# One layer: differential attention, mLSTM branch, gated mixing, FFN and final norm

A Trainium2 kernel in Tile, and a series of changes to it. Each change is traced through the code, then its result is given.

Weights are cut into pieces that `load` brings in through the Sync queue and `issue` splits into high and low F32R parts in the three-slot tags `raw`, `hi` and `lo`; `mm3` multiplies them in three products into `ps` banks. Each projection is a generator in `chunks`, and `advance` runs its steps between the parts of `attn`, `gates` and `mlstm`, so that TensorE has work while Vector and Scalar finish a softmax or a gate. A Python clock, moved by `tick`, decides when functions given to `later` are emitted, which fixes code order only. Data dependencies and slot releases, tracked per tile, order the engines. The last FFN segment keeps its split weights in `x` and `t` slots and finishes one block of 128 rows at a time.

## The inputs

The reference program's inputs, by name, type and shape:

~~~text
x: float32 [1, 512, 2048]
norm1_w: float32 [1, 2048]
w_in: float32 [1, 2048, 10256]
b_igate: float32 [1, 2, 4]
b_fgate: float32 [1, 2, 4]
b_branch_gate: float32 [1, 4096]
mlstm_norm_w: float32 [1, 1024]
lam_q1: float32 [1, 64]
lam_k1: float32 [1, 64]
lam_q2: float32 [1, 64]
lam_k2: float32 [1, 64]
attn_norm_w: float32 [1, 128]
w_branch_m: float32 [1, 1024, 2048]
w_branch_a: float32 [1, 1024, 2048]
w_out: float32 [1, 2048, 2048]
norm2_w: float32 [1, 2048]
w_ffn_in: float32 [1, 2048, 11264]
w_ffn_out: float32 [1, 5632, 2048]
final_norm_w: float32 [2048]
~~~

## The kernel

This version passes the check below.

~~~python
import math
from contextlib import ExitStack
import numpy as np
import concourse.bacc as bacc
import concourse.bass as bass
import concourse.tile as tile
from concourse import mybir
from concourse.bass_utils import run_bass_kernel_spmd
from concourse.masks import make_identity
F32 = mybir.dt.float32
F32R = mybir.dt.float32r
AF = mybir.ActivationFunctionType
ALU = mybir.AluOpType
AX = mybir.AxisListType
PSUM = bass.MemoryType.PSUM
DRAM = bass.MemoryType.DRAM
P = 128
S = 512
NT = S // P
D = 2048
KD = D // P
DFF = 5632
NFF = DFF // P
NSEG = 11
FPS = NFF // NSEG
AH = 8
ADH = 64
ADV = 128
MH = 4
MDK = 128
MDV = 256
MW = MH * MDV
AW = AH * ADV
EPS = 1e-6
CAP = 15.0
LAM_INIT = 0.8 - 0.6 * math.exp(-0.3 * 0)
O_MQ, O_MK, O_MV, O_MO, O_MG = 0, 512, 1024, 2048, 3072
O_AQ, O_AK, O_AV, O_GT = 3088, 4112, 5136, 6160
def _pack(w, cols, kt):
    w = w[:, cols]
    n = w.shape[0] // (kt * P)
    return np.ascontiguousarray(
        w.reshape(n, kt, P, w.shape[1]).transpose(0, 2, 1, 3).reshape(n, P, kt * w.shape[1]))
def _cols(*spans):
    return np.concatenate([np.arange(a, a + n) for a, n in spans])
def pack_inputs(inp):
    f = {k: np.asarray(v) for k, v in inp.items()}
    w_in = f["w_in"][0]
    a = {}
    x = f["x"][0]
    a["x"] = np.ascontiguousarray(x.reshape(NT, P, D))
    a["xT"] = np.ascontiguousarray(x.T.reshape(KD, P, S))
    def stack(w, spans, kt):
        return np.concatenate([_pack(w, _cols(*s), kt) for s in spans])
    a["w_aqk"] = stack(w_in, [[(O_AQ + h * 128, 128), (O_AK + h * 128, 128)] for h in range(AH)], 4)
    a["w_av"] = stack(w_in, [[(O_AV + p * 256, 256)] for p in range(AH // 2)], 4)
    a["w_mv0"] = stack(w_in, [[(O_MV, 256), (O_MG, 16)]], 4)
    a["w_mv"] = stack(w_in, [[(O_MV + h * 256, 256)] for h in range(1, MH)], 4)
    a["w_mqk"] = stack(w_in, [[(O_MQ + h * 128, 128), (O_MK + h * 128, 128)] for h in range(MH)], 4)
    a["w_mo"] = stack(w_in, [[(O_MO + h * 256, 256)] for h in range(MH)], 4)
    a["w_gm"] = stack(w_in, [[(O_GT + c * 256, 256)] for c in range(8)], 4)
    a["w_ga"] = stack(w_in, [[(O_GT + D + c * 256, 256)] for c in range(8)], 4)
    a["w_bm"] = stack(f["w_branch_m"][0], [[(c * 256, 256)] for c in range(8)], 4)
    a["w_ba"] = stack(f["w_branch_a"][0], [[(c * 256, 256)] for c in range(8)], 4)
    a["w_out"] = stack(f["w_out"][0], [[(c * 512, 512)] for c in range(4)], 2)
    a["w_ffi"] = stack(f["w_ffn_in"][0], [[(j * P, P), (DFF + j * P, P)] for j in range(NFF)], 4)
    wo = f["w_ffn_out"][0].reshape(NSEG, FPS // 2, 2, P, 4, 512)
    a["w_ffo"] = np.ascontiguousarray(
        wo.transpose(0, 4, 1, 3, 2, 5).reshape(NSEG * 4 * (FPS // 2), P, 1024))
    def col(v, n):
        return np.ascontiguousarray(v.reshape(n, P).T)
    a["n1w"] = col(f["norm1_w"][0], KD)
    a["n2w"] = col(f["norm2_w"][0], KD)
    a["bbr"] = col(f["b_branch_gate"][0], 2 * KD)
    a["mnw"] = col(f["mlstm_norm_w"][0], MW // P)
    a["anw"] = col(f["attn_norm_w"][0], 1)
    a["fnw"] = np.ascontiguousarray(f["final_norm_w"].reshape(1, D))
    gb = np.stack([f["b_igate"][0], f["b_fgate"][0]], axis=1)
    a["gbias"] = np.ascontiguousarray(gb.reshape(1, 16))
    a["lam"] = np.concatenate(
        [f[n][0] for n in ("lam_q1", "lam_k1", "lam_q2", "lam_k2")]).reshape(1, 256)
    inv = np.float32(10000.0) ** (-np.arange(0, ADH, 2, dtype=np.float32) / np.float32(ADH))
    ang = np.arange(S, dtype=np.float32)[:, None] * inv[None, :].astype(np.float32)
    c, s = np.cos(ang).T.astype(np.float32), np.sin(ang).T.astype(np.float32)
    a["cosr"] = np.ascontiguousarray(np.concatenate([c, c, c, c]))
    a["sinr"] = np.ascontiguousarray(np.concatenate([-s, s, -s, s]))
    return a
def build(ctx, tc, a, out):
    nc = tc.nc
    V, A, G, T = nc.vector, nc.scalar, nc.gpsimd, nc.tensor
    const = ctx.enter_context(tc.tile_pool(name="const", bufs=1))
    small = ctx.enter_context(tc.tile_pool(name="small", bufs=4))
    wpool = ctx.enter_context(tc.tile_pool(name="wpool", bufs=3))
    xpool = ctx.enter_context(tc.tile_pool(name="xpool", bufs=32))
    tpool = ctx.enter_context(tc.tile_pool(name="tpool", bufs=39))
    ppool = ctx.enter_context(tc.tile_pool(name="ppool", bufs=4))
    pspool = ctx.enter_context(tc.tile_pool(name="pspool", bufs=8, space=PSUM))
    dpool = ctx.enter_context(tc.tile_pool(name="dpool", bufs=1, space=DRAM))
    def ps(name):
        return pspool.tile([P, 512], F32, tag="ps", name=name)
    def t_(name, dt=F32, shape=(P, 512)):
        return tpool.tile(list(shape), dt, tag="t", name=name)
    def x_(name, dt=F32):
        return xpool.tile([P, 512], dt, tag="x", name=name)
    def sm(name, n, tag=None, bufs=None):
        return small.tile([P, n], F32, tag=tag or name, name=name, bufs=bufs)
    PAIRS = ((0, 0), (0, 1), (1, 0))
    def mm3(dst, lhs, rhs, first, last, skip=False):
        for i, (l, r) in enumerate(PAIRS):
            T.matmul(dst, lhs[l], rhs[r], start=first and i == 0, stop=last and i == 2,
                     skip_group_check=skip)
    def split(src, hi, lo):
        A.copy(hi, src)
        V.tensor_tensor(lo, src, hi.bitcast(F32), ALU.subtract)
    chunks, pieces, raws, ready = [], [], [], []
    AHEAD = 2
    n2 = FPS // 2
    def chunk(name, srcs, kt, cols, body):
        first = len(pieces)
        pieces.extend((f"{name}_{i}", s_, kt, cols) for i, s_ in enumerate(srcs))
        chunks.append((name, body(name, iter(range(first, first + len(srcs))))))
    def load(n):
        while len(raws) <= min(n, len(pieces) - 1):
            name, src, kt, cols = pieces[len(raws)]
            raw = wpool.tile([P, kt * cols], F32, tag="raw", name=f"raw_{name}")
            nc.sync.dma_start(raw, src)
            raws.append(raw)
    def issue(n):
        load(n)
        while len(ready) <= min(n, len(pieces) - 1):
            name, src, kt, cols = pieces[len(ready)]
            raw = raws[len(ready)]
            raws[len(ready)] = None
            if name.startswith(LAST):
                ready.append(hold(raw, name))
                continue
            hi = wpool.tile([P, kt * cols], F32R, tag="hi", name=f"whi_{name}")
            lo = wpool.tile([P, kt * cols], F32R, tag="lo", name=f"wlo_{name}")
            split(raw, hi, lo)
            ready.append(tuple(w.rearrange("p (k c) -> p k c", k=kt) for w in (hi, lo)))
    LAST = f"fo{NSEG - 1}_"
    def hold(raw, name):
        w = [], []
        for k in range(2):
            al = x_ if int(name.split("_")[-1]) < 2 * n2 else t_
            hh, ll = al(f"h_{name}_{k}", F32R), al(f"l_{name}_{k}", F32R)
            split(raw[:, k * 512:(k + 1) * 512], hh, ll)
            w[0].append(hh)
            w[1].append(ll)
        return w
    def take(it):
        n = next(it)
        issue(n + (AHEAD if n < len(pieces) - 12 else 12))
        w = ready[n]
        ready[n] = None
        return w
    done, tasks, clock = set(), [], [0]
    def later(ns, fn):
        tasks.append((clock[0] + ns, fn))
        tasks.sort(key=lambda t: t[0])
    def tick(ns):
        clock[0] += ns
        while tasks and tasks[0][0] <= clock[0]:
            tasks.pop(0)[1]()
    def advance(ns):
        while ns > 0 and chunks:
            name, body = chunks[0]
            step = next(body, None)
            if step is None:
                chunks.pop(0)
                done.add(name)
            else:
                ns -= step
                tick(step)
    def until(ready_):
        while not ready_():
            advance(1)
    def upto(name):
        while name not in done:
            advance(1)
    MM = 216
    def proj_a(name, it, act, nk, post, mid=None):
        blk = [ps(f"{name}_b{b}") for b in range(2)]
        for g in range(nk // 4):
            w = take(it)
            for k in range(4):
                kk = g * 4 + k
                for b in range(2):
                    sl = slice(b * P, (b + 1) * P)
                    mm3(blk[b], [w[0][:, k, sl], w[1][:, k, sl]], act[kk], kk == 0, kk == nk - 1)
                yield 6 * MM
            if mid:
                mid(g)
        post(blk)
    def proj_b(name, it, mg, post):
        if mg:
            banks = [ps(f"{name}_p{t}") for t in range(NT)]
            view = [banks[t][:, :272] for t in range(NT)]
        else:
            banks = [ps(f"{name}_p{t}") for t in range(2)]
            view = [banks[t // 2][:, (t % 2) * 256:(t % 2) * 256 + 256] for t in range(NT)]
        for g in range(4):
            w = take(it)
            for k in range(4):
                kk = g * 4 + k
                for t in range(NT):
                    sl = slice(t * P, (t + 1) * P)
                    mm3(view[t], [xs[kk][0][:, sl], xs[kk][1][:, sl]], [w[0][:, k], w[1][:, k]],
                        kk == 0 and (mg or t % 2 == 0), kk == KD - 1, skip=not mg)
                yield 6 * MM
        post(view)
    def proj_n(name, it, act, nk, post, mid=None):
        acc = [ps(f"{name}_{t}") for t in range(NT)]
        for g in range(nk // 2):
            w = take(it)
            for k in range(2):
                kk = g * 2 + k
                for t in range(NT):
                    sl = slice(t * P, (t + 1) * P)
                    mm3(acc[t], [act[kk][0][:, sl], act[kk][1][:, sl]], [w[0][:, k], w[1][:, k]],
                        kk == 0, kk == nk - 1)
                yield 12 * MM
            if mid:
                mid(g)
        post(acc)
    ident = const.tile([P, P], F32, name="ident")
    make_identity(nc, ident)
    ones = const.tile([P, P], F32, name="ones")
    G.memset(ones, 1.0)
    zero = const.tile([P, P], F32, name="zero")
    G.memset(zero, 0.0)
    mhalf = const.tile([P, 16], F32, name="mhalf")
    G.memset(mhalf, -0.5)
    maskf = const.tile([P, P], F32, name="maskf")
    maskb = const.tile([P, P], F32, name="maskb")
    G.affine_select(out=maskf, in_=zero, pattern=[[1, P]], base=0, channel_multiplier=-1,
                    compare_op=ALU.is_ge, fill=-1e30)
    G.affine_select(out=maskb, in_=zero, pattern=[[-1, P]], base=0, channel_multiplier=1,
                    compare_op=ALU.is_ge, fill=-1e30)
    def cload(name, n, bcast=False):
        t = const.tile([P, n], F32, name=f"c_{name}")
        G.dma_start(t, a[name].broadcast_to([P, n]) if bcast else a[name])
        return t
    def pow_rstd(dst, ss, n, width):
        m = sm("pw_in", 16)
        V.tensor_scalar(m[:, :width], ss, 1.0 / n, EPS, ALU.mult, ALU.add)
        G.tensor_tensor(dst, m[:, :width], mhalf[:, :width], ALU.pow)
    def bc_rows(cols, name):
        p = ps(name)
        for t in range(NT):
            dg = small.tile([P, P], F32, tag="diag", name=f"{name}_d{t}", bufs=2)
            V.tensor_scalar(dg, ident, cols[:, t:t + 1], None, ALU.mult)
            T.matmul(p[:, t * P:(t + 1) * P], ones, dg, start=True, stop=True)
        return p
    xs, q, vals, sig, mqk, mval, has, hms = [], {}, {}, {}, {}, {}, [], []
    mixs, h2s, fg = [], [None] * KD, {}
    rstd1 = const.tile([P, NT], F32, name="rstd1")
    env = {}
    def rope(p, name, scale, key):
        t = t_(f"{name}_t")
        A.copy(t, p)
        sw = t_(f"{name}_sw")
        for c in range(2):
            b = c * 64
            G.dma_start(sw[b:b + 32], t[b + 32:b + 64])
            G.dma_start(sw[b + 32:b + 64], t[b:b + 32])
        def rest():
            V.tensor_tensor(t, t, env["cosr"], ALU.mult)
            V.tensor_tensor(sw, sw, env["sinr"], ALU.mult)
            V.tensor_tensor(t, t, sw, ALU.add)
            hc = [t_(f"{name}_h{c}", F32R) for c in range(2)]
            l = t_(f"{name}_l", F32R)
            for c in range(2):
                own, oth = slice(c * 64, c * 64 + 64), slice(64 - c * 64, 128 - c * 64)
                scaled_split(t[own], scale, hc[c][own], l[own])
                G.dma_start(hc[c][oth], l[own] if key[1] == 0 else hc[c][own])
            later(5000, lambda: q.__setitem__(key, (hc, l)))
        later(14000 if key[0] == 0 else 9000, rest)
    def qk_chunk(h):
        def post(b):
            rope(b[0], f"q{h}", ADH ** -0.5, (h, 0))
            rope(b[1], f"k{h}", 1.0, (h, 1))
        chunk(f"aqk{h}", [a["w_aqk"][h * 4 + i] for i in range(4)], 4, 256,
              lambda n, it: proj_a(n, it, xs, KD, post))
    def scaled_split(src, scale, hi, lo):
        A.activation(hi, src, AF.Copy, scale=scale)
        V.scalar_tensor_tensor(lo, src, scale, hi.bitcast(F32), ALU.mult, ALU.subtract)
    def v_chunk(p):
        def post(view):
            h = [t_(f"av{p}_h{i}", F32R) for i in range(2)]
            l = [t_(f"av{p}_l{i}", F32R) for i in range(2)]
            for t in range(NT):
                sl = slice((t % 2) * 256, (t % 2) * 256 + 256)
                scaled_split(view[t], rstd1[:, t:t + 1], h[t // 2][:, sl], l[t // 2][:, sl])
            vals[p] = (h, l)
        chunk(f"av{p}", [a["w_av"][p * 4 + i] for i in range(4)], 4, 256,
              lambda n, it: proj_b(n, it, False, post))
    def sig_chunk(key, w, c, bias=None, off=0):
        def post(b):
            for i in range(2):
                t = t_(f"{key}{c}_t{i}")
                V.tensor_tensor(t, b[i], env["rbc"], ALU.mult)
                if bias is None:
                    A.activation(t, t, AF.Sigmoid)
                else:
                    A.activation(t, t, AF.Sigmoid, bias=bias[:, off + 2 * c + i:off + 2 * c + i + 1])
                sig[key, 2 * c + i] = t
        chunk(f"{key}{c}", [a[w][c * 4 + i] for i in range(4)], 4, 256,
              lambda n, it: proj_a(n, it, xs, KD, post))
    def ba_chunk(c):
        def post(b):
            for i in range(2):
                k = 2 * c + i
                s_ = sig.pop(("ga", k))
                V.tensor_tensor(s_, b[i], s_, ALU.mult)
                G.dma_start(env["mixa"][k], s_)
        chunk(f"ba{c}", [a["w_ba"][c * 2 + i] for i in range(2)], 4, 256,
              lambda n, it: proj_a(n, it, has, AW // P, post))
    def bm_chunk(c):
        def post(b):
            for i in range(2):
                k = 2 * c + i
                ma = t_(f"mixa{k}")
                G.dma_start(ma, env["mixa"][k])
                s_ = sig.pop(("gm", k))
                V.tensor_tensor(s_, b[i], s_, ALU.mult)
                V.tensor_tensor(ma, ma, s_, ALU.add)
                hh, ll = x_(f"mixh{k}", F32R), x_(f"mixl{k}", F32R)
                split(ma, hh, ll)
                mixs.append((hh, ll))
        chunk(f"bm{c}", [a["w_bm"][c * 2 + i] for i in range(2)], 4, 256,
              lambda n, it: proj_a(n, it, hms, MW // P, post))
    def mqk_chunk(h):
        def post(b):
            r = []
            for i, sc in ((0, 1.0), (1, MDK ** -0.5)):
                t = t_(f"mqk{h}_t{i}")
                V.scalar_tensor_tensor(t, b[i], sc, env["rbc"], ALU.mult, ALU.mult)
                hh, ll = t_(f"mqk{h}_h{i}", F32R), t_(f"mqk{h}_l{i}", F32R)
                split(t, hh, ll)
                r.append((hh, ll))
            mqk[h] = r
        chunk(f"mqk{h}", [a["w_mqk"][h * 4 + i] for i in range(4)], 4, 256,
              lambda n, it: proj_a(n, it, xs, KD, post))
    def mv_chunk(h):
        def post(view):
            vh = ppool.tile([P, NT, 258], F32R, tag="p", name=f"mvh{h}")
            vl = ppool.tile([P, NT, 258], F32R, tag="p", name=f"mvl{h}")
            if h == 0:
                gate_inputs(view)
            V.tensor_copy(vh[:, :, 256:258], ones[:, 0:8].rearrange("p (t c) -> p t c", c=2))
            V.tensor_copy(vl[:, :, 256:258], zero[:, 0:8].rearrange("p (t c) -> p t c", c=2))
            for t in range(NT):
                scaled_split(view[t][:, :256], rstd1[:, t:t + 1], vh[:, t, 0:256], vl[:, t, 0:256])
            mval[h] = (vh, vl)
        if h == 0:
            chunk("mv0", [a["w_mv0"][i] for i in range(4)], 4, 272,
                  lambda n, it: proj_b(n, it, True, post))
        else:
            chunk(f"mv{h}", [a["w_mv"][(h - 1) * 4 + i] for i in range(4)], 4, 256,
                  lambda n, it: proj_b(n, it, False, post))
    x1 = [[None] * 4 for _ in range(NT)]
    ss2p = sm("ss2p", 16, bufs=1)
    def x1_turn(c):
        for kk in range(c * 4, c * 4 + 4):
            tp = ps(f"x1T{kk}")
            for t in range(NT):
                T.transpose(tp[:, t * P:(t + 1) * P],
                            x1[t][c][:, (kk % 4) * P:(kk % 4 + 1) * P], ident)
            al = t_ if kk < KD // 2 else x_
            hh, ll = al(f"h2h{kk}", F32R), al(f"h2l{kk}", F32R)
            scaled_split(tp, n2w[:, kk:kk + 1], hh, ll)
            h2s[kk] = (hh, ll)
    def wo_chunk(c):
        def mid(g):
            if g == 0:
                for t in range(NT):
                    x1[t][c] = t_(f"x1_{t}_{c}")
                    G.dma_start(x1[t][c], a["x"][t][:, c * 512:(c + 1) * 512])
            if g == 2 and 0 <= c - 1 < 2:
                x1_turn(c - 1)
        def post(acc):
            for t in range(NT):
                V.tensor_tensor(x1[t][c], acc[t], x1[t][c], ALU.add)
                j = t_(f"x1j{t}_{c}")
                A.activation(j, x1[t][c], AF.Square, accum_out=ss2p[:, t * 4 + c:t * 4 + c + 1])
            if c == 3:
                x1_turn(2)
                x1_turn(3)
        chunk(f"wo{c}", [a["w_out"][c * 8 + i] for i in range(8)], 2, 512,
              lambda n, it: proj_n(n, it, mixs, KD, post, mid))
    def rstd2():
        ss2 = sm("ss4", NT, bufs=2)
        V.tensor_reduce(ss2, ss2p.rearrange("p (t c) -> p t c", c=4), AX.X, ALU.add)
        r = sm("rstd2", NT, bufs=1)
        pow_rstd(r, ss2, D, NT)
        env["rbc2"] = t_("rbc2")
        V.tensor_copy(env["rbc2"], bc_rows(r, "rbc2p"))
    def fi_chunk(j):
        def mid(g):
            if j == 0 and g == 0:
                rstd2()
        def post(b):
            g = t_(f"fg{j}")
            V.tensor_tensor(g, b[0], env["rbc2"], ALU.mult)
            sg = t_(f"fs{j}")
            A.activation(sg, g, AF.Sigmoid)
            u = t_(f"fu{j}")
            V.tensor_tensor(u, b[1], env["rbc2"], ALU.mult)
            V.tensor_tensor(u, u, g, ALU.mult)
            V.tensor_tensor(u, u, sg, ALU.mult)
            hh, ll = x_(f"fgh{j}", F32R), x_(f"fgl{j}", F32R)
            split(u, hh, ll)
            fg[j] = (hh, ll)
        chunk(f"fi{j}", [a["w_ffi"][j * 4 + i] for i in range(4)], 4, 256,
              lambda n, it: proj_a(n, it, h2s, KD, post, mid))
    ss3p = sm("ss3p", 16, bufs=1)
    class Seg:
        def __init__(self, s):
            self.s = s
        def __getitem__(self, k):
            return fg[self.s * FPS + k]
    def fo_chunk(s, c):
        def post(acc):
            for t in range(NT):
                V.tensor_tensor(x1[t][c], acc[t], x1[t][c], ALU.add)
        chunk(f"fo{s}_{c}", [a["w_ffo"][(s * 4 + c) * n2 + i] for i in range(n2)], 2, 512,
              lambda n, it: proj_n(n, it, Seg(s), FPS, post))
    def last_chunk():
        s = NSEG - 1
        def body(name, it):
            g = Seg(s)
            w = [[take(it) for _ in range(n2)] for c in range(4)]
            fnw = [t_(f"fnw{c}") for c in range(4)]
            for c in range(4):
                G.dma_start(fnw[c], a["fnw"][:, c * 512:(c + 1) * 512].broadcast_to([P, 512]))
            for t in range(NT):
                sl = slice(t * P, (t + 1) * P)
                xt = x1[t]
                for c in range(4):
                    acc = ps(f"{name}{c}_{t}")
                    for k in range(FPS):
                        wk = w[c][k // 2]
                        mm3(acc, [g[k][0][:, sl], g[k][1][:, sl]],
                            [wk[0][k % 2], wk[1][k % 2]], k == 0, k == FPS - 1)
                    V.tensor_tensor(xt[c], acc, xt[c], ALU.add)
                    j = t_(f"x2j{t}_{c}")
                    A.activation(j, xt[c], AF.Square, accum_out=ss3p[:, t * 4 + c:t * 4 + c + 1])
                    if c < 3:
                        V.tensor_tensor(xt[c], xt[c], fnw[c], ALU.mult)
                    yield 12 * MM
                ss = sm("ss1", 1)
                V.tensor_reduce(ss, ss3p[:, t * 4:t * 4 + 4], AX.X, ALU.add)
                r = sm("rstd3", 1)
                pow_rstd(r, ss, D, 1)
                for c in range(4):
                    if c == 3:
                        V.scalar_tensor_tensor(xt[c], xt[c], r, fnw[c], ALU.mult, ALU.mult)
                    elif c == 2:
                        V.tensor_scalar(xt[c], xt[c], r, None, ALU.mult)
                    else:
                        A.activation(xt[c], xt[c], AF.Copy, scale=r)
                    (nc.sync if c % 2 else nc.scalar).dma_start(
                        out[t][:, c * 512:(c + 1) * 512], xt[c])
        chunk(LAST, [a["w_ffo"][s * 4 * n2 + i] for i in range(4 * n2)], 2, 512, body)
    def attn(h):
        qh = q.pop((h, 0))[0]
        kh, kl = q.pop((h, 1))
        vp = vals[h // 2]
        hp = ps(f"ha{h}")
        pT = {}
        pr = {}
        def scores(qt):
            sl = slice(qt * P, (qt + 1) * P)
            nm, lsum, pc = sm("nm", 2), sm("lsum", 2), []
            for c in range(2):
                cs = slice(c * 64, c * 64 + 64)
                sc = ps(f"s{h}_{qt}_{c}")
                T.matmul(sc, qh[c][:, sl], kh[c], start=True, stop=False)
                T.matmul(sc, qh[c][cs, sl], kl[cs], start=False, stop=True)
                V.tensor_reduce(nm[:, c:c + 1], sc, AX.X, ALU.max, negate=True)
                e = t_(f"e{h}_{qt}_{c}")
                A.activation(e, sc, AF.Exp, bias=nm[:, c:c + 1], accum_out=lsum[:, c:c + 1])
                pc.append(e)
            tick(4 * MM)
            r = sm("rl", 2)
            V.reciprocal(r, lsum)
            V.tensor_scalar(r[:, 1:2], r[:, 1:2], nlam, None, ALU.mult)
            V.tensor_scalar(pc[1], pc[1], r[:, 1:2], None, ALU.mult)
            V.scalar_tensor_tensor(pc[0], pc[0], r[:, 0:1], pc[1], ALU.mult, ALU.add)
            pr[qt] = pc[0]
        def turn(qt):
            if qt % 2 == 0:
                pT[qt // 2] = [ppool.tile([P, NT, 256], F32R, tag="p", name=f"pT{n}{h}_{qt}")
                               for n in "hl"]
            tp = ps(f"tp{h}_{qt}")
            src = pr.pop(qt)
            for kt in range(NT):
                T.transpose(tp[:, kt * P:(kt + 1) * P], src[:, kt * P:(kt + 1) * P], ident)
            sl = slice((qt % 2) * P, (qt % 2 + 1) * P)
            th, tl = pT[qt // 2]
            split(tp.rearrange("p (k q) -> p k q", k=NT), th[:, :, sl], tl[:, :, sl])
        def values(pair):
            th, tl = pT.pop(pair)
            for kt in range(NT):
                o = (kt % 2) * 256 + (h % 2) * P
                mm3(hp[:, pair * 256:(pair + 1) * 256],
                    [vp[0][kt // 2][:, o:o + P], vp[1][kt // 2][:, o:o + P]],
                    [th[:, kt], tl[:, kt]], kt == 0, kt == NT - 1)
        scores(0)
        advance(FILL)
        turn(0)
        scores(1)
        advance(FILL)
        turn(1)
        scores(2)
        values(0)
        advance(FILL)
        turn(2)
        scores(3)
        advance(FILL)
        turn(3)
        advance(1500)
        values(1)
        hr = t_(f"hr{h}")
        A.copy(hr, hp)
        sq = t_(f"hsq{h}")
        V.tensor_tensor(sq, hr, hr, ALU.mult)
        def norm1():
            st = ps(f"hss{h}")
            for t in range(NT):
                T.matmul(st[:, t:t + 1], sq[:, t * P:(t + 1) * P], ones[:, 0:1],
                         start=True, stop=True)
            rs = sm("hrs", NT)
            pow_rstd(rs, st[:, :NT], ADV, NT)
            def norm2():
                o = t_(f"hn{h}")
                V.scalar_tensor_tensor(o, bc_rows(rs, f"hbc{h}"), anw8, hr, ALU.mult, ALU.mult)
                ha.append(o)
            later(2600, norm2)
        later(2600, norm1)
    gnat = const.tile([P, 64], F32, name="gnat")
    negm_d = dpool.tile([8, S], F32, name="negm_d")
    def gate_inputs(view):
        g = sm("g_z", 64, bufs=1)
        for t in range(NT):
            V.scalar_tensor_tensor(g[:, t * 16:(t + 1) * 16], view[t][:, 256:272],
                                   rstd1[:, t:t + 1], gbias, ALU.mult, ALU.add)
        env["g"] = g
    def gates():
        g = env["g"]
        A.activation(g, g, AF.Tanh, scale=1.0 / CAP)
        u = sm("g_u", 64, bufs=1)
        V.tensor_scalar(u, g, CAP, None, ALU.mult)
        ug = u.rearrange("p (t d y h) -> p t d y h", t=NT, d=2, y=2)
        ab = sm("g_ab", 64, bufs=1)
        V.scalar_tensor_tensor(ab, u, -1.0, u, ALU.mult, ALU.max)
        e = sm("g_e", 64, bufs=1)
        A.activation(e, ab, AF.Exp, scale=-1.0)
        z = sm("g_zz", 64, bufs=1)
        V.tensor_scalar(z, e, 2.0, None, ALU.add)
        V.reciprocal(z, z)
        V.tensor_tensor(z, e, z, ALU.mult)
        z2 = sm("g_z2", 64, bufs=1)
        V.tensor_tensor(z2, z, z, ALU.mult)
        pl = sm("g_pl", 64, bufs=1)
        V.tensor_scalar(pl, z2, 1.0 / 17.0, 1.0 / 15.0, ALU.mult, ALU.add)
        for c in (13, 11, 9, 7, 5, 3, 1):
            V.tensor_tensor(pl, pl, z2, ALU.mult)
            V.tensor_scalar(pl, pl, 1.0 / c, None, ALU.add)
        V.scalar_tensor_tensor(pl, pl, 2.0, z, ALU.mult, ALU.mult)
        V.tensor_scalar(ab, u, 0.0, None, ALU.min)
        V.tensor_tensor(pl, ab, pl, ALU.subtract)
        plg = pl.rearrange("p (t d y h) -> p t d y h", t=NT, d=2, y=2)
        advance(8000)
        rr = []
        for d in range(2):
            for y in range(2):
                src = plg if y else ug
                tp = ps(f"gt{d}{y}")
                for t in range(NT):
                    T.transpose(tp[0:4, t * P:(t + 1) * P], src[:, t, d, y, :], ident)
                r = t_(f"grow{d}{y}", shape=(4, 512))
                V.tensor_copy(r, tp[0:4])
                rr.append(r)
        on = t_("gone", shape=(4, 512))
        V.memset(on, 1.0)
        zr = t_("gzero", shape=(4, 512))
        V.memset(zr, 0.0)
        nat = []
        for d in range(2):
            ir, fr = rr[2 * d:2 * d + 2]
            st = 1 if d == 0 else -1
            b = t_(f"gb{d}", shape=(4, 512))
            V.tensor_tensor_scan(b[:, ::st], on, fr[:, ::st], 0.0, ALU.mult, ALU.add)
            V.tensor_tensor(ir, ir, b, ALU.subtract)
            m = t_(f"gm{d}", shape=(4, 512))
            V.tensor_tensor_scan(m[:, ::st], ir[:, ::st], zr, 0.0, ALU.max, ALU.max)
            V.tensor_tensor(b, b, m, ALU.add)
            V.tensor_scalar(b, b, -1.0, 87.0, ALU.mult, ALU.min)
            em = t_(f"ge{d}", shape=(4, 512))
            A.activation(em, b, AF.Exp)
            V.tensor_scalar(m, m, -1.0, None, ALU.mult)
            G.dma_start(negm_d[d * 4:d * 4 + 4], m)
            nat.append((ir, em))
        advance(16000)
        gn = ps("gnat_p")
        for d in range(2):
            for t in range(NT):
                for i, src in enumerate(nat[d]):
                    o = (i * 2 + d) * 16 + t * 4
                    T.transpose(gn[:, o:o + 4], src[:, t * P:(t + 1) * P], ident[0:4, 0:4])
        V.tensor_copy(gnat, gn[:, :64])
    def acol(d, h, t):
        o = d * 16 + t * 4 + h
        return gnat[:, o:o + 1]
    def ecol(d, h, t):
        o = 32 + d * 16 + t * 4 + h
        return gnat[:, o:o + 1]
    def mlstm(h):
        (qh, ql), (kh, kl) = mqk.pop(h)
        v = mval.pop(h)
        mo = [sig.pop(("mo", 2 * h + b)) for b in range(2)]
        nm = []
        for d in range(2):
            m = t_(f"nM{h}_{d}")
            G.dma_start(m, negm_d[d * 4 + h:d * 4 + h + 1, :].broadcast_to([P, S]))
            nm.append(m)
        parts = [[], []]
        for i in range(NT):
            sl = slice(i * P, (i + 1) * P)
            ws = []
            for d in range(2):
                md = sm("md", P, bufs=2)
                V.tensor_tensor(md, nm[d][:, sl], maskf if d == 0 else maskb, ALU.min)
                w = t_(f"mw{h}_{i}_{d}")
                ac = acol(d, h, i)
                A.activation(w[:, sl], md, AF.Exp, bias=ac)
                rest = slice((i + 1) * P, S) if d == 0 else slice(0, i * P)
                if rest.stop > rest.start:
                    A.activation(w[:, rest], nm[d][:, rest], AF.Exp, bias=ac)
                ws.append(w)
            sp = ps(f"ms{h}_{i}")
            mm3(sp, [kh[:, sl], kl[:, sl]], [qh, ql], True, True)
            for d in range(2):
                w = ws[d]
                full = slice(i * P, S) if d == 0 else slice(0, (i + 1) * P)
                V.tensor_tensor(w[:, full], sp[:, full], w[:, full], ALU.mult)
                hh, ll = t_(f"mah{h}_{i}_{d}", F32R), t_(f"mal{h}_{i}_{d}", F32R)
                split(w[:, full], hh[:, full], ll[:, full])
                parts[d].append((hh, ll))
            advance(3900)
        ss = sm("mss", NT)
        hs = []
        for j in range(NT):
            sl = slice(j * P, (j + 1) * P)
            res = []
            for d in range(2):
                pn = ps(f"mn{h}_{j}_{d}")
                rng = range(0, j + 1) if d == 0 else range(j, NT)
                for i in rng:
                    hh, ll = parts[d][i]
                    mm3(pn[:, :258], [hh[:, sl], ll[:, sl]], [v[0][:, i], v[1][:, i]],
                        i == rng[0], i == rng[-1])
                dn = sm("mdn", 1)
                V.tensor_scalar(dn, pn[:, 256:257], -1.0, None, ALU.mult)
                V.scalar_tensor_tensor(dn, pn[:, 256:257], ecol(d, h, j), dn, ALU.max, ALU.max)
                V.reciprocal(dn, dn)
                res.append((pn, dn))
            hf = t_(f"mh{h}_{j}", shape=(P, MDV))
            A.activation(hf, res[0][0][:, :256], AF.Copy, scale=res[0][1])
            V.scalar_tensor_tensor(hf, res[1][0][:, :256], res[1][1], hf, ALU.mult, ALU.add)
            jk = t_(f"mjk{h}_{j}", shape=(P, MDV))
            A.activation(jk, hf, AF.Square, accum_out=ss[:, j:j + 1])
            hs.append(hf)
            advance(1300)
        rs = sm("mrs", NT)
        pow_rstd(rs, ss, MDV, NT)
        for j in range(NT):
            A.activation(hs[j], hs[j], AF.Copy, scale=rs[:, j:j + 1])
        advance(5200)
        tp = [ps(f"mtp{h}_{b}") for b in range(2)]
        for j in range(NT):
            for b in range(2):
                T.transpose(tp[b][:, j * P:(j + 1) * P], hs[j][:, b * P:(b + 1) * P], ident)
        for b in range(2):
            o = t_(f"hm{h}_{b}")
            V.scalar_tensor_tensor(o, tp[b], mnw[:, h * 2 + b:h * 2 + b + 1], mo[b],
                                   ALU.mult, ALU.mult)
            hm.append(o)
    for c in ("aqk0", "av0", "aqk1", "aqk2", "av1", "aqk3", "aqk4", "av2", "aqk5", "aqk6", "av3",
              "aqk7"):
        (qk_chunk if c[1] == "q" else v_chunk)(int(c[-1]))
    mv_chunk(0)
    mqk_chunk(0)
    n1w = const.tile([P, KD], F32, name="c_n1w")
    nc.sync.dma_start(n1w, a["n1w"])
    xraw = []
    for k in range(KD):
        raw = t_(f"xraw{k}")
        nc.sync.dma_start(raw, a["xT"][k])
        xraw.append(raw)
        if k in (0, 3, 7):
            load(k // 3)
    for k in range(KD):
        raw = xraw[k]
        h, l = x_(f"xh{k}", F32R), x_(f"xl{k}", F32R)
        scaled_split(raw, n1w[:, k:k + 1], h, l)
        xs.append((h, l))
        if k in (0, 3, 7):
            issue(k // 3)
    for k in range(KD):
        raw = xraw[k]
        A.activation(raw, raw, AF.Square)
        if k > 1:
            (G if k % 2 else V).tensor_tensor(xraw[k % 2], xraw[k % 2], raw, ALU.add)
    n2w = cload("n2w", KD)
    bbr = cload("bbr", 2 * KD)
    mnw = cload("mnw", MW // P)
    anw = cload("anw", 1)
    gbias = cload("gbias", 16, True)
    lamv = cload("lam", 256, True)
    anw8 = const.tile([P, 1], F32, name="anw8")
    V.tensor_scalar(anw8, anw, 1.0 - LAM_INIT, None, ALU.mult)
    lam = const.tile([P, 2], F32, name="lam")
    nlam = const.tile([P, 1], F32, name="nlam")
    pr = sm("lampr", 128, bufs=1)
    V.tensor_tensor(pr[:, :64], lamv[:, 0:64], lamv[:, 64:128], ALU.mult)
    V.tensor_tensor(pr[:, 64:], lamv[:, 128:192], lamv[:, 192:256], ALU.mult)
    s2 = sm("lams", 2, bufs=1)
    V.tensor_reduce(s2, pr.rearrange("p (a b) -> p a b", a=2), AX.X, ALU.add)
    A.activation(lam, s2, AF.Exp)
    V.scalar_tensor_tensor(nlam, lam[:, 1:2], -LAM_INIT, lam[:, 0:1], ALU.add, ALU.subtract)
    upto("aqk0")
    advance(7 * 6 * MM)
    st = ps("xss")
    for t in range(NT):
        for i in range(2):
            T.matmul(st[:, t:t + 1], xraw[i][:, t * P:(t + 1) * P], ones[:, 0:1],
                     start=i == 0, stop=i == 1)
    pow_rstd(rstd1, st[:, :NT], D, NT)
    env["rbc"] = t_("rbc")
    V.tensor_copy(env["rbc"], bc_rows(rstd1, "rbcp"))
    for n in ("cosr", "sinr"):
        env[n] = t_(n)
        G.dma_start(env[n], a[n])
        V.tensor_tensor(env[n], env[n], env["rbc"], ALU.mult)
    upto("aqk1")
    FILL = 5600
    ha = []
    for h in range(AH):
        upto(f"av{h // 2}")
        until(lambda: (h, 1) in q)
        if h == 6:
            sig_chunk("ga", "w_ga", 0, bbr, KD)
        attn(h)
    until(lambda: len(ha) == AH)
    upto("mqk0")
    for c in range(8):
        if c:
            sig_chunk("ga", "w_ga", c, bbr, KD)
        ba_chunk(c)
    for h in range(MH):
        sig_chunk("mo", "w_mo", h)
        if h + 1 < MH:
            mqk_chunk(h + 1)
            mv_chunk(h + 1)
    for c in range(8):
        sig_chunk("gm", "w_gm", c, bbr, 0)
    for c in range(8):
        bm_chunk(c)
    for c in range(4):
        wo_chunk(c)
    for s in range(NSEG + 1):
        if s < NSEG:
            for j in range(s * FPS, (s + 1) * FPS):
                fi_chunk(j)
        if 0 < s < NSEG:
            for c in range(4):
                fo_chunk(s - 1, c)
    last_chunk()
    env["mixa"] = dpool.tile([KD, P, S], F32, name="mixa_d")
    for h in range(AH):
        hh, ll = t_(f"hah{h}", F32R), t_(f"hal{h}", F32R)
        split(ha[h], hh, ll)
        has.append((hh, ll))
    upto("ga0")
    gates()
    upto("ba7")
    hm = []
    for h in range(MH):
        upto(f"mo{h}")
        mlstm(h)
    for k in range(MW // P):
        hh, ll = t_(f"hmh{k}", F32R), t_(f"hml{k}", F32R)
        split(hm[k], hh, ll)
        hms.append((hh, ll))
    while chunks:
        advance(1)
def kernel(**inputs):
    arrays = pack_inputs(inputs)
    nc = bacc.Bacc("TRN2", target_bir_lowering=False, num_devices=1)
    a = {n: nc.dram_tensor(f"in_{n}", v.shape, mybir.dt.from_np(v.dtype), kind="ExternalInput").ap()
         for n, v in arrays.items()}
    out = nc.dram_tensor("out", (NT, P, D), F32, kind="ExternalOutput").ap()
    with tile.TileContext(nc) as tc:
        with ExitStack() as ctx:
            build(ctx, tc, a, out)
    r = run_bass_kernel_spmd(nc, [{f"in_{n}": v for n, v in arrays.items()}], core_ids=[0])
    return r.results[0]["out"].reshape(1, S, D)
~~~

## The check

Each version is built for the chip and then run in the instruction-level simulator with its race detector on. The run must end, and the outputs must be finite and agree with the reference within bounds. A version can fail by a data race (a PSUM bank conflict among them), a semaphore race, a deadlock, NaN or inf, wrong values, a read of memory that it has not written, or a refusal by the build. The simulator fills memory that was never written with NaN and refuses most reads of bytes that still belong to an earlier tile. Tile gives a tile its slot at its first write; tiles of one tag take their slots in the order in which the code first writes them, while other ready work may be reordered; a deadlock over slots is found when the kernel is built.

## Change 1, to the kernel above

~~~diff
--- before.py
+++ after.py
@@ -87,7 +87,18 @@
     return a
 def build(ctx, tc, a, out):
     nc = tc.nc
+    class Ord:
+        def __init__(self, e):
+            self.e = e
+        def __getattr__(self, n):
+            f = getattr(self.e, n)
+            def g(*x, **k):
+                r = f(*x, **k)
+                tc.keep_in_program_order(r)
+                return r
+            return g
     V, A, G, T = nc.vector, nc.scalar, nc.gpsimd, nc.tensor
+    A = Ord(A)
     const = ctx.enter_context(tc.tile_pool(name="const", bufs=1))
     small = ctx.enter_context(tc.tile_pool(name="small", bufs=4))
     wpool = ctx.enter_context(tc.tile_pool(name="wpool", bufs=3))
@@ -117,8 +128,13 @@
     n2 = FPS // 2
     def chunk(name, srcs, kt, cols, body):
         first = len(pieces)
-        pieces.extend((f"{name}_{i}", s_, kt, cols) for i, s_ in enumerate(srcs))
-        chunks.append((name, body(name, iter(range(first, first + len(srcs))))))
+        for i, s_ in enumerate(srcs):
+            if pieces and (first or i):
+                pieces.append((f"{name}_{i}", s_, kt, cols))
+            else:
+                pieces.extend((f"{name}_{i}{k}", s_[:, k * cols:(k + 1) * cols], 1, cols)
+                              for k in range(kt))
+        chunks.append((name, body(name, iter(range(first, len(pieces))))))
     def load(n):
         while len(raws) <= min(n, len(pieces) - 1):
             name, src, kt, cols = pieces[len(raws)]
@@ -150,7 +166,8 @@
         return w
     def take(it):
         n = next(it)
-        issue(n + (AHEAD if n < len(pieces) - 12 else 12))
+        held = len(pieces) - 8 * n2 // 2
+        issue(n + AHEAD if n + AHEAD < held - 1 else len(pieces))
         w = ready[n]
         ready[n] = None
         return w
@@ -181,16 +198,18 @@
     MM = 216
     def proj_a(name, it, act, nk, post, mid=None):
         blk = [ps(f"{name}_b{b}") for b in range(2)]
-        for g in range(nk // 4):
+        kk = g = 0
+        while kk < nk:
             w = take(it)
-            for k in range(4):
-                kk = g * 4 + k
+            for k in range(w[0].shape[1]):
                 for b in range(2):
                     sl = slice(b * P, (b + 1) * P)
                     mm3(blk[b], [w[0][:, k, sl], w[1][:, k, sl]], act[kk], kk == 0, kk == nk - 1)
+                kk += 1
                 yield 6 * MM
             if mid:
                 mid(g)
+            g += 1
         post(blk)
     def proj_b(name, it, mg, post):
         if mg:
@@ -526,19 +545,24 @@
         A.copy(hr, hp)
         sq = t_(f"hsq{h}")
         V.tensor_tensor(sq, hr, hr, ALU.mult)
-        def norm1():
+        def norm():
             st = ps(f"hss{h}")
-            for t in range(NT):
-                T.matmul(st[:, t:t + 1], sq[:, t * P:(t + 1) * P], ones[:, 0:1],
-                         start=True, stop=True)
+            T.matmul(st[0:1], ones[:, 0:1], sq, start=True, stop=True)
+            row = t_(f"hrow{h}", shape=(1, S))
+            A.copy(row, st[0:1])
+            sp = sm("hsp", NT)
+            G.dma_start(sp, row.rearrange("o (p j) -> o p j", j=NT))
             rs = sm("hrs", NT)
-            pow_rstd(rs, st[:, :NT], ADV, NT)
-            def norm2():
-                o = t_(f"hn{h}")
-                V.scalar_tensor_tensor(o, bc_rows(rs, f"hbc{h}"), anw8, hr, ALU.mult, ALU.mult)
-                ha.append(o)
-            later(2600, norm2)
-        later(2600, norm1)
+            pow_rstd(rs, sp, ADV, NT)
+            rd = dpool.tile([1, S], F32, name=f"hrs_d{h}")
+            G.dma_start(rd.rearrange("o (p j) -> (o p) j", j=NT), rs)
+            bc = t_(f"hbc{h}")
+            G.dma_start(bc, rd.broadcast_to([P, S]))
+            def rest():
+                V.scalar_tensor_tensor(hr, hr, anw8, bc, ALU.mult, ALU.mult)
+                ha.append(hr)
+            later(13000, rest)
+        later(4000, norm)
     gnat = const.tile([P, 64], F32, name="gnat")
     negm_d = dpool.tile([8, S], F32, name="negm_d")
     def gate_inputs(view):
@@ -696,19 +720,21 @@
     n1w = const.tile([P, KD], F32, name="c_n1w")
     nc.sync.dma_start(n1w, a["n1w"])
     xraw = []
+    def xload():
+        k = len(xraw)
+        if k < KD:
+            xraw.append(t_(f"xraw{k}"))
+            nc.sync.dma_start(xraw[k], a["xT"][k])
+    for k in range(5):
+        xload()
+        if k < 3:
+            load(k)
     for k in range(KD):
-        raw = t_(f"xraw{k}")
-        nc.sync.dma_start(raw, a["xT"][k])
-        xraw.append(raw)
-        if k in (0, 3, 7):
-            load(k // 3)
-    for k in range(KD):
-        raw = xraw[k]
         h, l = x_(f"xh{k}", F32R), x_(f"xl{k}", F32R)
-        scaled_split(raw, n1w[:, k:k + 1], h, l)
+        scaled_split(xraw[k], n1w[:, k:k + 1], h, l)
         xs.append((h, l))
-        if k in (0, 3, 7):
-            issue(k // 3)
+        xload()
+        advance(1)
     for k in range(KD):
         raw = xraw[k]
         A.activation(raw, raw, AF.Square)
~~~

The change keeps the Scalar engine's instructions in program order, splits the first weight piece, alters the prefetch in `take`, starts `aqk0` while `xT` still loads, and computes the head norm through a DRAM row. Two things are to be checked: whether every in-order `A.copy` that `issue` emits can get its `hi` slot without later Scalar work, and whether queued chunks outlast the delay before `rest` appends to `ha`.

The first piece becomes four, so 59 pieces are queued while the first heads run: `aqk7` is 47..50, `mv0` 51..54, `mqk0` 55..58. `held` is 51, so at n = 48 the test `n + AHEAD < held - 1` is 50 < 50, and `issue(len(pieces))` emits the Scalar copies up to `mqk0_3`. Heads start at chunk step 49 and spend 22 steps each, so this `take`, step 181, lies in `attn(5)`; `ga0` joins only at `h == 6`.

Matmuls of `aqk7` free `hi` slots until `mv0_0`, `mv0_1` and `mv0_2` hold all three. The copy for `mv0_3` needs `mv0_0`'s matmuls. Those first write `mv0_p0` at step 193, and tag `ps` puts `tp6_0` of `attn(6)` before it. `tp6_0` transposes probabilities from an `AF.Exp` that Scalar order keeps behind the `mv0_3` copy. The circle is closed.

After eight heads, step 225 of 240, 15 steps of 1296 remain. The delay 4000 takes 4 and 13000 takes 11, so `rest` would append; the `hi` wait already stops the build.

Verdict: it deadlocks.

Result: the version deadlocked.

~~~text
DeadlockException: Deadlock detected!
Tile whi_mv0_3_3303 (needed by I-3305, InstTensorCopy from kernel.py::96) is waiting for a slot of tag 'hi' of pool 'wpool' (bufs=3); all of that tag's slots are held by whi_mv0_0_3291, whi_mv0_1_3295, whi_mv0_2_3299.
Tile raw_mqk0_2_3283 (needed by I-3284, InstDMACopy from kernel.py::142) is waiting for a slot of tag 'raw' of pool 'wpool' (bufs=3); all of that tag's slots are held by raw_mqk0_0_3279, raw_mqk0_1_3281, raw_mv0_3_3277.
If the tiles on a line above must be live at the same time, raise bufs= for their tag or give some of them another tag.
  line 832, in kernel: with tile.TileContext(nc) as tc:
~~~

## Change 2, to the kernel above

~~~diff
--- before.py
+++ after.py
@@ -150,7 +150,8 @@
         return w
     def take(it):
         n = next(it)
-        issue(n + (AHEAD if n < len(pieces) - 12 else 12))
+        n_last = pieces[-1][0].startswith(LAST) * 4 * n2
+        issue(len(pieces) if n_last and n + AHEAD >= len(pieces) - n_last - 1 else n + AHEAD)
         w = ready[n]
         ready[n] = None
         return w
~~~

The change makes `take` prefetch `AHEAD` pieces everywhere, except that it issues all remaining pieces near the last chunk once that chunk is queued. Two things are to be checked: whether the `x` and `t` slots can hold every tile that `hold` writes when `issue(len(pieces))` first runs, and whether each piece is in `ready` before its `take` returns while the queue does not yet end in `LAST`.

The queue ends with the 4 * 2 = 8 pieces of "fo10_", after two pieces each of `fo9_0` to `fo9_3`. `n + AHEAD >= len(pieces) - n_last - 1` first holds at n = len(pieces) - 11, piece `fo9_2_1`. Every `fi` chunk stands earlier in the code, so the last reads of `h2s` and `rbc2` are already emitted. `hold` writes four tiles per piece, 16 by `x_` and 16 by `t_`. In `x`, `fg` of segments 9 and 10 keeps 2 * 4 * 2 = 16, and 16 + 16 fills exactly 32 slots. In `t`, `x1` keeps 16, so 32 of 39 are taken and 7 remain for four `fnw` tiles and the `x2j` tiles. All slots come free through earlier code.

Until `last_chunk()` is queued, `n_last` is 0 and the call is `issue(n + AHEAD)`. Piece n is queued, so min(n + 2, len(pieces) - 1) is no less than n, and the loop appends in index order until `ready[n]` exists. Pieces n, n + 1 and n + 2 use three `hi` and three `lo` slots; n - 1's matmuls, emitted earlier, free the third.

Verdict: it passes the check.

Result: the version passed the check.

## Change 3, to the kernel above

~~~diff
--- before.py
+++ after.py
@@ -262,8 +262,8 @@
         sw = t_(f"{name}_sw")
         for c in range(2):
             b = c * 64
-            G.dma_start(sw[b:b + 32], t[b + 32:b + 64])
-            G.dma_start(sw[b + 32:b + 64], t[b:b + 32])
+            nc.scalar.dma_start(sw[b:b + 32], t[b + 32:b + 64])
+            nc.scalar.dma_start(sw[b + 32:b + 64], t[b:b + 32])
         def rest():
             V.tensor_tensor(t, t, env["cosr"], ALU.mult)
             V.tensor_tensor(sw, sw, env["sinr"], ALU.mult)
~~~

The change issues the four half-swap copies from `t` into `sw` in `rope` on the Scalar queue instead of the GpSimd queue. Two things are to be checked: whether these DMAs, waiting on the Scalar queue for `t` or for a slot for `sw`, never block Scalar work that must come first, and whether the multiply of `sw` in `rest` waits for all four copies to land.

`A.copy(t, p)` stands just before the four DMAs and needs the projection's matmuls into `p` and a slot of tag `t`. The Trainium skill, "DMA: Bandwidth & Descriptors", says a DMA's semaphore wait sits on the issuing sequencer; here the awaited copy needs no later Scalar work. `sw` is still first written right after `t`, so the order within tag `t` is unchanged. At the fullest `rope`, `aqk4` during `attn(2)`, there are `rbc`, `cosr`, `sinr` (3), `av1` (4), two `hn`, five tiles each of heads 2 and 3, at most two `e`, and four new ones: no more than 25 of 39. Scalar instructions are not pinned to program order here either, so no slot wait closes a circle.

The four copies write partitions 0:32, 32:64, 64:96 and 96:128 of `sw`. `V.tensor_tensor(sw, sw, env["sinr"], ALU.mult)` reads all 128, so it depends on each copy and waits for each one's completion. The in-place multiply of `t` likewise follows the copies that read it. The delay given to `later` carries none of this. Both sides are F32, a plain transfer that the Scalar queue may issue.

Verdict: it passes the check.

Result: the version passed the check.

## Change 4, to the kernel above

~~~diff
--- before.py
+++ after.py
@@ -87,7 +87,18 @@
     return a
 def build(ctx, tc, a, out):
     nc = tc.nc
+    class Ord:
+        def __init__(self, e):
+            self.e = e
+        def __getattr__(self, n):
+            f = getattr(self.e, n)
+            def g(*x, **k):
+                r = f(*x, **k)
+                tc.keep_in_program_order(r)
+                return r
+            return g
     V, A, G, T = nc.vector, nc.scalar, nc.gpsimd, nc.tensor
+    A = Ord(A)
     const = ctx.enter_context(tc.tile_pool(name="const", bufs=1))
     small = ctx.enter_context(tc.tile_pool(name="small", bufs=4))
     wpool = ctx.enter_context(tc.tile_pool(name="wpool", bufs=3))
@@ -150,7 +161,8 @@
         return w
     def take(it):
         n = next(it)
-        issue(n + (AHEAD if n < len(pieces) - 12 else 12))
+        held = len(pieces) - 8 * n2 // 2
+        issue(n + AHEAD if n + AHEAD < held - 1 else len(pieces))
         w = ready[n]
         ready[n] = None
         return w
@@ -181,16 +193,18 @@
     MM = 216
     def proj_a(name, it, act, nk, post, mid=None):
         blk = [ps(f"{name}_b{b}") for b in range(2)]
-        for g in range(nk // 4):
+        kk = g = 0
+        while kk < nk:
             w = take(it)
-            for k in range(4):
-                kk = g * 4 + k
+            for k in range(w[0].shape[1]):
                 for b in range(2):
                     sl = slice(b * P, (b + 1) * P)
                     mm3(blk[b], [w[0][:, k, sl], w[1][:, k, sl]], act[kk], kk == 0, kk == nk - 1)
+                kk += 1
                 yield 6 * MM
             if mid:
                 mid(g)
+            g += 1
         post(blk)
     def proj_b(name, it, mg, post):
         if mg:
@@ -526,19 +540,24 @@
         A.copy(hr, hp)
         sq = t_(f"hsq{h}")
         V.tensor_tensor(sq, hr, hr, ALU.mult)
-        def norm1():
+        def norm():
             st = ps(f"hss{h}")
-            for t in range(NT):
-                T.matmul(st[:, t:t + 1], sq[:, t * P:(t + 1) * P], ones[:, 0:1],
-                         start=True, stop=True)
+            T.matmul(st[0:1], ones[:, 0:1], sq, start=True, stop=True)
+            row = t_(f"hrow{h}", shape=(1, S))
+            A.copy(row, st[0:1])
+            sp = sm("hsp", NT)
+            G.dma_start(sp, row.rearrange("o (p j) -> o p j", j=NT))
             rs = sm("hrs", NT)
-            pow_rstd(rs, st[:, :NT], ADV, NT)
-            def norm2():
-                o = t_(f"hn{h}")
-                V.scalar_tensor_tensor(o, bc_rows(rs, f"hbc{h}"), anw8, hr, ALU.mult, ALU.mult)
-                ha.append(o)
-            later(2600, norm2)
-        later(2600, norm1)
+            pow_rstd(rs, sp, ADV, NT)
+            rd = dpool.tile([1, S], F32, name=f"hrs_d{h}")
+            G.dma_start(rd.rearrange("o (p j) -> (o p) j", j=NT), rs)
+            bc = t_(f"hbc{h}")
+            G.dma_start(bc, rd.broadcast_to([P, S]))
+            def rest():
+                V.scalar_tensor_tensor(hr, hr, anw8, bc, ALU.mult, ALU.mult)
+                ha.append(hr)
+            later(13000, rest)
+        later(4000, norm)
     gnat = const.tile([P, 64], F32, name="gnat")
     negm_d = dpool.tile([8, S], F32, name="negm_d")
     def gate_inputs(view):
~~~

The change keeps the Scalar engine's instructions in program order, alters the prefetch rule in `take`, loops `proj_a` by piece size, and computes each head's norm through a DRAM row. Two things are to be checked: whether queued chunks advance the clock far enough for the last head's `rest` to append to `ha`, and whether every in-order `A.copy` from `issue` can get its `hi` slot without later Scalar work.

A chunk step is 6 * 216 = 1296. Heads start at step 49 and each spends 5 + 5 + 5 + 5 + 2 = 22; head 7's ropes land on the last step of `attn(6)`, so no `until` before a head adds one. Eight heads end at step 225, and with `ga0` the queue holds 15 * 16 = 240. The delay 4000 takes 4 steps and 13000 takes 11, so `rest` runs on the fifteenth and last: this place holds.

While `attn(5)` runs, 56 pieces are queued, `mv0` being 48..51, and `held` is 48. At n = 45, `aqk7_1`, step 181, the test is 47 < 47, so `issue(len(pieces))` emits Scalar copies up to `mqk0_3`. As `aqk7`'s matmuls finish, the three `hi` slots pass to `mv0_0`, `mv0_1`, `mv0_2`. The `mv0_3` copy waits for `mv0_0`'s matmuls, which first write `mv0_p0` at step 193. Tag `ps` puts `tp6_0` first, from `turn(0)` of `attn(6)`. Its transposes need that head's `AF.Exp`, which program order holds behind the `mv0_3` copy. Nothing in the ring can move.

Verdict: it deadlocks.

Result: the version deadlocked.

~~~text
DeadlockException: Deadlock detected!
Tile whi_mv0_3_3285 (needed by I-3287, InstTensorCopy from kernel.py::96) is waiting for a slot of tag 'hi' of pool 'wpool' (bufs=3); all of that tag's slots are held by whi_mv0_0_3273, whi_mv0_1_3277, whi_mv0_2_3281.
Tile raw_mqk0_2_3265 (needed by I-3266, InstDMACopy from kernel.py::137) is waiting for a slot of tag 'raw' of pool 'wpool' (bufs=3); all of that tag's slots are held by raw_mqk0_0_3261, raw_mqk0_1_3263, raw_mv0_3_3259.
If the tiles on a line above must be live at the same time, raise bufs= for their tag or give some of them another tag.
  line 825, in kernel: with tile.TileContext(nc) as tc:
~~~

## Change 5, to the kernel above

~~~diff
--- before.py
+++ after.py
@@ -87,7 +87,18 @@
     return a
 def build(ctx, tc, a, out):
     nc = tc.nc
+    class Ord:
+        def __init__(self, e):
+            self.e = e
+        def __getattr__(self, n):
+            f = getattr(self.e, n)
+            def g(*x, **k):
+                r = f(*x, **k)
+                tc.keep_in_program_order(r)
+                return r
+            return g
     V, A, G, T = nc.vector, nc.scalar, nc.gpsimd, nc.tensor
+    A = Ord(A)
     const = ctx.enter_context(tc.tile_pool(name="const", bufs=1))
     small = ctx.enter_context(tc.tile_pool(name="small", bufs=4))
     wpool = ctx.enter_context(tc.tile_pool(name="wpool", bufs=3))
@@ -181,13 +192,14 @@
     MM = 216
     def proj_a(name, it, act, nk, post, mid=None):
         blk = [ps(f"{name}_b{b}") for b in range(2)]
-        for g in range(nk // 4):
+        kk = g = 0
+        while kk < nk:
             w = take(it)
-            for k in range(4):
-                kk = g * 4 + k
+            for k in range(w[0].shape[1]):
                 for b in range(2):
                     sl = slice(b * P, (b + 1) * P)
                     mm3(blk[b], [w[0][:, k, sl], w[1][:, k, sl]], act[kk], kk == 0, kk == nk - 1)
+                kk += 1
                 yield 6 * MM
             if mid:
                 mid(g)
@@ -526,19 +538,24 @@
         A.copy(hr, hp)
         sq = t_(f"hsq{h}")
         V.tensor_tensor(sq, hr, hr, ALU.mult)
-        def norm1():
+        def norm():
             st = ps(f"hss{h}")
-            for t in range(NT):
-                T.matmul(st[:, t:t + 1], sq[:, t * P:(t + 1) * P], ones[:, 0:1],
-                         start=True, stop=True)
+            T.matmul(st[0:1], ones[:, 0:1], sq, start=True, stop=True)
+            row = t_(f"hrow{h}", shape=(1, S))
+            A.copy(row, st[0:1])
+            sp = sm("hsp", NT)
+            G.dma_start(sp, row.rearrange("o (p j) -> o p j", j=NT))
             rs = sm("hrs", NT)
-            pow_rstd(rs, st[:, :NT], ADV, NT)
-            def norm2():
-                o = t_(f"hn{h}")
-                V.scalar_tensor_tensor(o, bc_rows(rs, f"hbc{h}"), anw8, hr, ALU.mult, ALU.mult)
-                ha.append(o)
-            later(2600, norm2)
-        later(2600, norm1)
+            pow_rstd(rs, sp, ADV, NT)
+            rd = dpool.tile([1, S], F32, name=f"hrs_d{h}")
+            G.dma_start(rd.rearrange("o (p j) -> (o p) j", j=NT), rs)
+            bc = t_(f"hbc{h}")
+            G.dma_start(bc, rd.broadcast_to([P, S]))
+            def rest():
+                V.scalar_tensor_tensor(hr, hr, anw8, bc, ALU.mult, ALU.mult)
+                ha.append(hr)
+            later(13000, rest)
+        later(4000, norm)
     gnat = const.tile([P, 64], F32, name="gnat")
     negm_d = dpool.tile([8, S], F32, name="negm_d")
     def gate_inputs(view):
@@ -696,19 +713,21 @@
     n1w = const.tile([P, KD], F32, name="c_n1w")
     nc.sync.dma_start(n1w, a["n1w"])
     xraw = []
+    def xload():
+        k = len(xraw)
+        if k < KD:
+            xraw.append(t_(f"xraw{k}"))
+            nc.sync.dma_start(xraw[k], a["xT"][k])
+    for k in range(5):
+        xload()
+        if k < 3:
+            load(k)
     for k in range(KD):
-        raw = t_(f"xraw{k}")
-        nc.sync.dma_start(raw, a["xT"][k])
-        xraw.append(raw)
-        if k in (0, 3, 7):
-            load(k // 3)
-    for k in range(KD):
-        raw = xraw[k]
         h, l = x_(f"xh{k}", F32R), x_(f"xl{k}", F32R)
-        scaled_split(raw, n1w[:, k:k + 1], h, l)
+        scaled_split(xraw[k], n1w[:, k:k + 1], h, l)
         xs.append((h, l))
-        if k in (0, 3, 7):
-            issue(k // 3)
+        xload()
+        advance(1)
     for k in range(KD):
         raw = xraw[k]
         A.activation(raw, raw, AF.Square)
~~~

The change keeps the Scalar engine's instructions in program order, loops `proj_a` by piece size, starts `aqk0` while `xT` still loads, and computes each head's norm through a DRAM row. Two things are to be checked: whether in-order Scalar copies issued 12 pieces ahead by `take` can get `hi` slots without later Scalar work, and whether the `g` passed to `mid` leaves `rbc2` correct for every reader.

During `attn(5)` 56 pieces are queued: `aqk7` is 44..47, `mv0` 48..51, `mqk0` 52..55. Heads begin at chunk step 49 and use 22 steps each, so step 177, the first of `aqk7`, falls in the fourth `advance(FILL)` of `attn(5)`, before `ga0` is queued. There n = 44 is not below 56 - 12, and `issue(56)` emits Scalar copies for every remaining piece. `aqk7`'s matmuls free `hi` slots in turn, until `mv0_0`, `mv0_1` and `mv0_2` hold the three. The copy for `mv0_3` needs `mv0_0`'s matmuls. These first write `mv0_p0` at step 193, in `attn(6)`, after `turn(0)` has written `tp6_0` of the same tag `ps`. `tp6_0` reads probabilities made by an `AF.Exp` that stands behind the `mv0_3` copy in Scalar order. Copy, matmuls, transpose and `Exp` wait in a ring.

In `proj_a` no line raises `g`, so `fi0` calls `mid(0)` four times and `rstd2` runs four times. Each run reads the same finished `ss2p`, and every `post` reads the last `rbc2`: repeated work with equal values. The `hi` ring is what stops the build.

Verdict: it deadlocks.

Result: the version deadlocked.

~~~text
DeadlockException: Deadlock detected!
Tile whi_mv0_3_3254 (needed by I-3256, InstTensorCopy from kernel.py::96) is waiting for a slot of tag 'hi' of pool 'wpool' (bufs=3); all of that tag's slots are held by whi_mv0_0_3242, whi_mv0_1_3246, whi_mv0_2_3250.
Tile raw_mqk0_2_3230 (needed by I-3231, InstDMACopy from kernel.py::137) is waiting for a slot of tag 'raw' of pool 'wpool' (bufs=3); all of that tag's slots are held by raw_mqk0_0_3226, raw_mqk0_1_3228, raw_mv0_3_3224.
If the tiles on a line above must be live at the same time, raise bufs= for their tag or give some of them another tag.
  line 825, in kernel: with tile.TileContext(nc) as tc:
~~~
